# A change to a kernel

A Trainium2 kernel in raw Bass. Each change is traced through the code before it is run; then its result is given, and at the end why.

## The inputs

From the reference program:

~~~python
D_MODEL = 2048
BATCH = 1
SEQ = 256
DEPTH = 2
DEC_BATCH = 8
DEC_SEQ = 8
PAST_LEN = 2048
PAGE_SIZE = 128
M_HEADS = 8
M_DQK = D_MODEL // (2 * M_HEADS)
M_DV = D_MODEL // M_HEADS
M_CHUNK = 64
GATE_CAP = 15.0
H_DK = 128
H_HEADS = D_MODEL // H_DK
H_DV = D_MODEL // H_HEADS
H_FDIM = H_HEADS * H_DK
H_CHUNK = 32
FF_DIM = -(-8 * D_MODEL // (3 * 256)) * 256
N_MLSTM = (DEPTH + 1) // 2
N_HGRN = DEPTH // 2
M_IN = 2 * M_HEADS * M_DQK + 2 * M_HEADS * M_DV + 2 * M_HEADS
H_IN = 2 * H_FDIM + 2 * H_HEADS * H_DV
EPS = 1e-6
kernel_name = 'hybrid_mlstm_hgrn2_step'
_drawn_inputs = setup_inputs
def setup_inputs(seed: int = 0) -> dict:
    key = jax.random.key(seed)
    ks = jax.random.split(key, 24)
    nrm = jax.random.normal
    f32 = jnp.float32
    return {
        'x_prompt': nrm(ks[0], (BATCH, SEQ, D_MODEL), f32),
        'x_sample': nrm(ks[1], (DEC_BATCH, DEC_SEQ, D_MODEL), f32),
        'state_mlstm_C': 0.5 * nrm(ks[2], (N_MLSTM, DEC_BATCH, M_HEADS, M_DQK, M_DV), f32),
        'state_mlstm_n': jnp.abs(nrm(ks[3], (N_MLSTM, DEC_BATCH, M_HEADS, M_DQK), f32)),
        'state_mlstm_m': nrm(ks[4], (N_MLSTM, DEC_BATCH, M_HEADS), f32),
        'state_hgrn_S': 0.5 * nrm(ks[5], (N_HGRN, DEC_BATCH, H_HEADS, H_DK, H_DV), f32),
        'norm_mix_g': 1.0 + 0.02 * nrm(ks[6], (DEPTH, D_MODEL), f32),
        'norm_ffn_g': 1.0 + 0.02 * nrm(ks[7], (DEPTH, D_MODEL), f32),
        'norm_final_g': 1.0 + 0.02 * nrm(ks[8], (D_MODEL,), f32),
        'mlstm_w_in': nrm(ks[9], (N_MLSTM, D_MODEL, M_IN), f32) * D_MODEL ** -0.5,
        'mlstm_b_gates': jnp.concatenate([0.1 * nrm(ks[10], (N_MLSTM, M_HEADS), f32),
                                          3.0 + 3.0 * jax.random.uniform(ks[11], (N_MLSTM, M_HEADS), f32)], axis=-1),
        'mlstm_head_norm_g': 1.0 + 0.02 * nrm(ks[12], (N_MLSTM, M_HEADS * M_DV), f32),
        'mlstm_w_out': nrm(ks[13], (N_MLSTM, M_HEADS * M_DV, D_MODEL), f32) * (M_HEADS * M_DV) ** -0.5,
        'hgrn_w_in': nrm(ks[14], (N_HGRN, D_MODEL, H_IN), f32) * D_MODEL ** -0.5,
        'hgrn_lower_bounds': 0.1 * nrm(ks[15], (DEPTH, H_FDIM), f32),
        'hgrn_g_norm_g': 1.0 + 0.02 * nrm(ks[16], (N_HGRN, H_HEADS * H_DV), f32),
        'hgrn_w_out': nrm(ks[17], (N_HGRN, H_HEADS * H_DV, D_MODEL), f32) * (H_HEADS * H_DV) ** -0.5,
        'ffn_w_up': nrm(ks[18], (DEPTH, D_MODEL, 2 * FF_DIM), f32) * D_MODEL ** -0.5,
        'ffn_w_down': nrm(ks[19], (DEPTH, FF_DIM, D_MODEL), f32) * FF_DIM ** -0.5,
    }
def setup_inputs(seed=0):
    import zlib
    import numpy as np
    out = dict(_drawn_inputs(seed))
    spreads = {}
    factors = {'norm_final_g': 8.181,
     'mlstm_head_norm_g': 3.888,
     'hgrn_g_norm_g': 21.439,
     'norm_ffn_g': 2.93}
    for name, (base, spread) in spreads.items():
        noise = np.random.default_rng([zlib.crc32(name.encode()), seed]).standard_normal(out[name].shape)
        drawn = base * np.exp(spread * noise) if base else spread * noise
        out[name] = __import__('jax').numpy.asarray(drawn.astype(out[name].dtype))
    for name, factor in factors.items():
        out[name] = (out[name] * factor).astype(out[name].dtype)
    return out
~~~

## The kernel

This version passes the check below. Parts that the changes do not touch are left out, as marked.

~~~python
from contextlib import ExitStack
import concourse.bass as bass
from concourse import mybir
P = 128
D = 2048
KT = D // P
TP = 256
NB, TB = 8, 8
TS = NB * TB
T = TP + TS
ROW_GROUPS = 4
TW = T + TS
MH, MDV = 8, 256
# ... lines 14 to 21 left out
FAR = 1e30
# ... lines 23 to 28 left out
class Phase:
    def __init__(self, name, base, iters, per, k, ring, raw_before, weights, rows, columns, banks=2):
        self.name, self.base, self.iters, self.per, self.k = name, base, iters, per, k
        self.ring, self.raw_before, self.weights, self.rows, self.columns = ring, raw_before, weights, rows, columns
# ... lines 33 to 45 left out
class FirstTiles(Phase):
    ORDER = (0, 1, 2, 3, 4, 5, (0, 1), (2, 3), 6, 7)
    def __init__(self, name, base, raw_before, weights):
        super().__init__(name, base, 1, len(self.ORDER), KT, 3, raw_before, weights, weights.rearrange("(k p) m -> p k m", p=P), None)
    def small(self, s):
        return isinstance(self.ORDER[s], tuple)
# ... lines 52 to 63 left out
def plan(w_m_in, w_m_out, w_h_in, w_h_out, w_up, w_down):
    phases, raw = [], [0, 0, 0, 0]
    def add(name, iters, per, k, weights, row0, columns, ring=4, banks=2):
        rows = weights.rearrange("(k p) m -> p k m", p=P)[:, row0:row0 + k, :]
        base = phases[-1].end if phases else 0
        phases.append(Phase(name, base, iters, per, k, ring, list(raw), weights, rows, columns, banks))
        for slot in range(ring):
            raw[slot] += iters * per // ring
    def project(name, weights):
        base = phases[-1].end
        phases.append(FirstTiles(name + "_first", base, list(raw), weights))
        for s in range(phases[-1].per):
            raw[phases[-1].slot(s)] += 1
        add(name, 2, 4, KT, weights, 0, [((8 + s) * P, 4 * P) for s in range(4)])
        phases[-1].first_tile = 8
    def ffn(layer):
        for g, (first, n) in enumerate(GROUPS):
# ... lines 81 to 83 left out
    q, k, v, o = 0, MH * P, 2 * MH * P, 2 * MH * P + MH * MDV
    add("m_in", MH, 6, KT, w_m_in, 0,
        [(k, P), (v, MDV), (v + P, MDV), (q, P), (o, MDV), (o + P, MDV)], ring=3)
# ... lines 87 to 92 left out
def need(engine, semaphore, value):
    if not isinstance(value, int) or value > 0:
        engine.wait_ge(semaphore, value)
def trunk(nc, x_prompt, x_sample, C_in, n_in, m_in, S_in, norm_mix_g, norm_ffn_g, norm_final_g,
# ... lines 97 to 102 left out
    with ExitStack() as ctx:
        ctx.enter_context(nc.allow_non_contiguous_dma(reason="64 stabilisers and 16 biases, one word each"))
        def sb(name, shape, dt=F32):
            return ctx.enter_context(nc.sbuf_tensor(name, shape, dt))
        def sem(name):
            return ctx.enter_context(nc.semaphore(name))
# ... lines 109 to 112 left out
        g_lo = sb("g_lo", [P, KT, T], F32R)
# ... lines 114 to 117 left out
        ones = sb("ones", [P, P])
        tree_mask = sb("tree_mask", [P, len(LEVELS), 3 * 32], I8)
        own_group = sb("own_group", [P, ROW_GROUPS, 32], I8)
        seq_mask = sb("seq_mask", [P, NB])
        half_mask = sb("half_mask", [P, 2])
# ... lines 123 to 129 left out
        eps_col = sb("eps_col", [P, 1])
        n_cols = sb("n_cols", [P, NB, MH])
        n_new = sb("n_new", [P, (NB + 1) * MH])
        gate_cols = sb("gate_cols", [P, 3, 3, MH])
        spread = sb("spread", [P, NB + TS])
        gate_bias = sb("gate_bias", [40, 2])
        m0 = sb("m0", [MH, NB])
# ... lines 137 to 142 stand in the diff
                self.at = at
            def __call__(self, *shape, parts=P):
                n = 1
                for d in shape:
                    n *= d
                assert self.at + n <= ARENA, (self.at, n)
                v = arena[0:parts, self.at:self.at + n]
                self.at += n
# ... lines 151 to 153 left out
        def group(g):
            return slice(32 * g, 32 * g + 32)
# ... lines 156 to 161 left out
        def packed(v):
            return v.rearrange("p (g w) -> p g w", g=4)
# ... lines 164 to 168 left out
        NROWS = T + NB + TS + TW
        R_DECAY, R_INTER, R_EM = T, T + NB, T + NB + TS
        top = Carve(ARENA - (TP + P + TS))
        penal = top(TP + P + TS)
        n_stage = penal[0:(NB + 1) * MH, 0:P]
        rows_main = g_hi[:, KT - 2:, :].rearrange("p a t -> p (a t)")[:, 0:R_EM]
        head_rows = g_lo[:, KT - 2, 0:P]
        carve = Carve()
        x_tok = carve(3, D)
        vec_rows = carve(P, parts=7 * KT)
        bound_rows = carve(P, parts=2 * KT)
        n_rows = carve(P, parts=TS)
# ... lines 181 to 185 left out
        sq_diag = square.rearrange("p a t -> p (a t)")[:, 0:TP + TS]
        tree = carve(len(LEVELS), P)
        row_pick, wg = carve(40), carve(KT, 2 * MH)
        assert carve.at <= ARENA - (TP + P + TS)
        gate_parts = sumsq
        carve = Carve()
        carve.at = 2 * TW + 2 * TW + 2 * T
        z_gate, t_gate, row_b = carve(T), carve(T), carve(T)
# ... lines 194 to 214 stand in the diff
        q_far = carve(SEG)
        at_q1 = carve.at - SEG - T + P
        q_across = arena[:, at_q1:at_q1 + 2 * (T - P)].rearrange("p (a s) -> p a s", a=2)[:, :, 0:SEG]
        hk, k0, hi_T = (carve(TW) for _ in range(3))
        k_exp = h_logf
        at_pairs = carve.at
        pairs = [carve(level_width(l)) for l in LEVELS]
# ... lines 222 to 228 left out
        S = carve(NB, P)
# ... lines 230 to 235 left out
        assert after_levels.at <= at_pairs + sum(level_width(l) for l in LEVELS)
        carve = Carve()
        fa, f_sig, f_full = carve(2, T), carve(2, T), carve(2, T)
        fu = carve(T)
        carve = Carve()
        y_tok = carve(3, D)
        y_T = carve(2, T)
        y_end = carve.at
        assert y_end <= ARENA - (TP + P + TS)
        bank = [ctx.enter_context(nc.psum_tensor(f"bank{i}", [P, 512], F32)) for i in range(8)]
        MX = bank[2:8]
# ... lines 247 to 251 left out
        squares_out = [v[:, 7:14, :].rearrange("p a t -> p (a t)")[:, half * D // 2:(half + 1) * D // 2]
                       for v in (g_hi, g_lo) for half in range(2)]
# ... lines 254 to 256 left out
        NEW_C, NEW_S = (0, 2, 3, 5), (0, 1, 2, 3)
        raw_landed = [sem(f"raw_landed{i}") for i in range(4)]
        passed = sem("passed")
        hi_done, lo_done = sem("hi_done"), sem("lo_done")
        gemm_done, evac_done = sem("gemm_done"), sem("evac_done")
        X_PARTS = ((0, 2), (2, 6), (6, 11), (11, KT))
        x_landed = [sem(f"x_landed{i}") for i in range(len(X_PARTS))]
        mix_landed, gains_landed, vectors_landed, wg_landed = (sem(n + "_landed") for n in ("mix", "gains", "vectors", "wg"))
        ones_ready, consts_ready, masks_ready = sem("ones_ready"), sem("consts_ready"), sem("masks_ready")
        x_turned, cols_turned, cols_kept = sem("x_turned"), sem("cols_turned"), sem("cols_kept")
        zeros_ready, wg_ready = sem("zeros_ready"), sem("wg_ready")
        x_kept_dve, x_kept_act = sem("x_kept_dve"), sem("x_kept_act")
        lb_diff, lb_exp = sem("lb_diff"), sem("lb_exp")
        gate_parts_done, gate_parts_kept, gates_done = sem("gate_parts_done"), sem("gate_parts_kept"), sem("gates_done")
        rows_hi, rows_ready = sem("rows_hi"), sem("rows_ready")
        gates_scaled, gates_capped, gates_summed, gates_exp = sem("gates_scaled"), sem("gates_capped"), sem("gates_summed"), sem("gates_exp")
        sq_cols_ready, sq_diag_ready = sem("sq_cols_ready"), sem("sq_diag_ready")
        rows_turned, rows_kept, m_stored = sem("rows_turned"), sem("rows_kept"), sem("m_stored")
        x_done, x_hi_done, x_sq_done, x_lo_done = sem("x_done"), sem("x_hi_done"), sem("x_sq_done"), sem("x_lo_done")
        sumsq_ready, sum_done, rstd_ready = sem("sumsq_ready"), sem("sum_done"), sem("rstd_ready")
        m_row, m_turned, m_kept, m_expo, m_weights = sem("m_row"), sem("m_turned"), sem("m_kept"), sem("m_expo"), sem("m_weights")
        m_den, m_ratio, m_oturned = sem("m_den"), sem("m_ratio"), sem("m_oturned")
# ... lines 279 to 285 stand in the diff
        g_gsig, g_scaled = sem("g_gsig"), sem("g_scaled")
        g_fsig, g_f, g_logf = sem("g_fsig"), sem("g_f"), sem("g_logf")
        g_sums, g_exps = sem("g_sums"), sem("g_exps")
        g_diff, g_pairexp = [sem(f"g_diff{i}") for i in range(3)], [sem(f"g_pairexp{i}") for i in range(3)]
        g_pair, g_keys, g_turned, g_levels = sem("g_pair"), sem("g_keys"), sem("g_turned"), sem("g_levels")
        g_ikept, g_kkept, g_ihalf, g_o, g_rstd, g_oturned = (sem("g_" + n) for n in ("ikept", "kkept", "ihalf", "o", "rstd", "oturned"))
        g_Sp = sem("g_Sp")
        g_S, g_full, g_hi_done, g_gated = sem("g_S"), sem("g_full"), sem("g_hi_done"), sem("g_gated")
        S_landed, S_stored = sem("S_landed"), sem("S_stored")
        f_a, f_sig_done, f_hidden = sem("f_a"), sem("f_sig_done"), sem("f_hidden")
        y_gained, y_turned, y_kept = sem("y_gained"), sem("y_turned"), sem("y_kept")
        y_scaled_dve, y_scaled_act, y_stored = sem("y_scaled_dve"), sem("y_scaled_act"), sem("y_stored")
# ... lines 298 to 304 left out
        def load_tile(sp, ph, it, s):
            n = ph.base + it * ph.per + s
            base, step = ph.columns[s]
            column = base + it * step if isinstance(it, int) else sp.snap(base + it * step)
            freed = n - 3 + 1
            need(sp, lo_done, 2 * freed if isinstance(it, int) else sp.snap(2 * freed))
            if not isinstance(it, int):
# ... lines 312 to 314 left out
        def half_of(ph, s, half):
            return slice(half * ph.blocks(s) * P // 2, (half + 1) * ph.blocks(s) * P // 2)
# ... lines 317 to 327 left out
        def split_low(dve, ph, it, s, parts=(0, 1)):
            n = ph.base + it * ph.per + s
            for half in parts:
                part = half_of(ph, s, half)
                dve.wait_ge(hi_done, 2 * n + half + 1)
                dve.tensor_tensor(split_into(w_lo, h_lo, ph, s)[:, part], raw[:, ph.slot(s), part],
                                  split_into(w_hi, h_hi, ph, s)[:, part].bitcast(F32), ALU.subtract).then_inc(lo_done, 1)
# ... lines 335 to 345 left out
        def small_tile(pe, ph, s, outs):
            pe.wait_ge(lo_done, 2 * (ph.base + s + 1))
            for t, out in enumerate(outs):
                for i in range(2):
                    c = slice((2 * i + t) * P, (2 * i + t + 1) * P)
# ... lines 351 to 353 left out
                    pe.matmul(out, tile_hi, g_lo[:, k, :], start=False, stop=False)
# ... lines 355 to 373 left out
        def x_tile_dve(dve, r, j, parity, first):
            if NORM_GAIN[r] is not None:
                dve.wait_ge(x_hi_done, r * KT + j + 1)
                dve.scalar_tensor_tensor(h_lo[:, bass.ds(j, 1), :], x[:, bass.ds(j, 1), :],
                                         gains[:, bass.ds(NORM_GAIN[r] + j, 1)],
                                         h_hi[:, bass.ds(j, 1), :].bitcast(F32),
                                         ALU.mult, ALU.subtract).then_inc(x_lo_done, 1)
# ... lines 381 to 391 left out
        def norm_pe(pe, r):
            pe.wait_ge(sumsq_ready, (r + 1) * KT)
            pe.matmul(MX[5][:, 0:T], ones[:, :], sumsq, start=True, stop=True).then_inc(sum_done, 1)
# ... lines 395 to 442 left out
        def _(pool):
# ... lines 444 to 447 left out
            pool.affine_select(out=ident[:, :], in_=ones[:, :], pattern=[[-1, P]], compare_op=ALU.is_equal,
                               fill=0.0, base=0, channel_multiplier=1).then_inc(ones_ready, 1)
# ... lines 450 to 462 left out
            pool.affine_select(out=penal[:, 0:TP], in_=penal[:, 0:TP], pattern=[[1, TP]], compare_op=ALU.is_ge,
                               fill=FAR, base=0, channel_multiplier=-1)
# ... lines 465 to 467 left out
            pool.affine_select(out=tail, in_=tail, pattern=[[TB, NB], [1, TB]], compare_op=ALU.is_ge,
                               fill=FAR, base=0, channel_multiplier=-1)
            pool.affine_select(out=seq_mask[:, :], in_=seq_mask[:, :], pattern=[[-TB, NB]], compare_op=ALU.is_ge,
                               fill=0.0, base=0, channel_multiplier=1)
            starts = [[-80, 2], [-32, 2], [-TB, 2]]
            pool.affine_select(out=quarters, in_=quarters, pattern=starts, compare_op=ALU.is_ge,
                               fill=0.0, base=0, channel_multiplier=1)
            pool.drain()
            pool.affine_select(out=quarters, in_=quarters, pattern=[[-step, n] for step, n in starts], compare_op=ALU.is_ge,
                               fill=0.0, base=TB - 1, channel_multiplier=-1)
            pool.affine_select(out=seq_mask[:, :], in_=seq_mask[:, :], pattern=[[TB, NB]], compare_op=ALU.is_ge,
                               fill=0.0, base=TB - 1, channel_multiplier=-1)
            pool.affine_select(out=tail, in_=tail, pattern=[[-TB, NB], [0, TB]], compare_op=ALU.is_ge,
                               fill=FAR, base=0, channel_multiplier=1)
# ... lines 482 to 488 left out
            levels = [(tree[:, i, :].rearrange("p (n h r) -> p n h r", h=2, r=l)[:, :, 1, :], P // (2 * l), l)
                      for i, l in enumerate(LEVELS[1:])]
# ... lines 491 to 495 left out
            for v, n, l in levels:
                pool.affine_select(out=v, in_=v, pattern=[[-2 * l, n], [0, l]], compare_op=ALU.is_ge,
                                   fill=0.0, base=0, channel_multiplier=1)
            pool.affine_select(out=diag, in_=diag, pattern=[[-1, P]], compare_op=ALU.is_equal,
                               fill=0.0, base=0, channel_multiplier=1)
            pool.affine_select(out=own_group[:, :, :], in_=own_group[:, :, :], pattern=[[-32, ROW_GROUPS], [0, 32]],
                               compare_op=ALU.is_ge, fill=0.0, base=0, channel_multiplier=1)
            pool.drain()
            for v, n, l in levels:
                pool.affine_select(out=v, in_=v, pattern=[[2 * l, n], [0, l]], compare_op=ALU.is_ge,
                                   fill=0.0, base=l - 1, channel_multiplier=-1)
            pool.affine_select(out=own_group[:, :, :], in_=own_group[:, :, :], pattern=[[32, ROW_GROUPS], [0, 32]],
                               compare_op=ALU.is_ge, fill=0.0, base=31, channel_multiplier=-1)
            pool.drain()
            for j in range(1, ROW_GROUPS):
# ... lines 511 to 516 left out
            pool.affine_select(out=sample, in_=sample, pattern=[[0, len(LEVELS)], [0, 32]], compare_op=ALU.is_ge,
                               fill=0.0, base=TS - 1, channel_multiplier=-1).then_inc(masks_ready, 1)
# ... lines 519 to 521 left out
            pool.dma_start(m_prompt[0].rearrange("a h -> h a"), row_m[0:MH, TP - 1:TP]).then_inc(m_stored, 16)
            pool.dma_start(m_out[0].rearrange("b h -> h b"), row_m[0:MH, TP + TB - 1:T:TB]).then_inc(m_stored, 16)
            pool.wait_ge(m_stored, 32)
            def store_C(h):
                pool.wait_ge(m_C1, h + 1)
                apart(pool)
                at = h
                pool.dma_start(C_dst[bass.ds(at, 1)], C).then_inc(C_stored, 16)
                pool.dma_start(C_prompt[0, 0, bass.ds(at, 1)], C_p).then_inc(C_stored, 16)
# ... lines 531 to 537 left out
            pool.dma_start(n_out[0].rearrange("b h c -> (b h) c"), n_stage[0:TS, :]).then_inc(n_stored, 16)
            pool.dma_start(n_prompt[0, 0], n_stage[TS:TS + MH, :]).then_inc(n_stored, 16)
# ... lines 540 to 542 left out
            def store_S(h):
                pool.wait_ge(g_S, h + 1)
                apart(pool)
                at = h
                pool.dma_start(S_dst[bass.ds(at, 1)], S).then_inc(S_stored, 16)
                pool.dma_start(S_prompt[0, 0, bass.ds(at, 1)], S_p).then_inc(S_stored, 16)
# ... lines 549 to 555 left out
        def _(act):
# ... lines 557 to 574 left out
            for at, out in enumerate(squares_out):
                b, half = divmod(at, 2)
                last = act.activation(out, x_tok[:, b, half * D // 2:(half + 1) * D // 2], ACT.Square,
                                      accum_out=sq_cols[:, at:at + 1])
# ... lines 579 to 581 left out
            def gate_rows():
# ... lines 583 to 590 left out
                act.activation(t_gate[32:32 + MH], t_gate[32:32 + MH], ACT.Ln, bias=ones[32:32 + MH, 0:1]).then_inc(gates_capped, 1)
# ... lines 592 to 595 left out
                act.activation(rows8[:, R_EM:R_EM + TP], row_m[0:MH, 0:TP], ACT.Exp, scale=-1.0)
                act.activation(in_quarters(rows8[:, R_EM + TP:]), packed(row_m[0:MH, TP:T]), ACT.Exp, scale=-1.0)
# ... lines 598 to 601 left out
            def m2(h):
                act.wait_ge(m_turned, h + 1)
                need(act, m_C1, h)
                act.activation(k_tok, MX[2][:, 0:3 * P].rearrange("p (a b) -> p a b", a=3), ACT.Copy)
                act.wait_ge(m_expo, h + 1)
                act.activation(spread[:, :], MX[0][:, T:T + NB + TS], ACT.Copy).then_inc(m_kept, 1)
                act.activation(att[:, 0:TP + P], att[:, 0:TP + P], ACT.Exp, scale=-1.0)
                act.activation(in_quarters(att[:, TP + P:]), in_quarters(att[:, TP + P:]), ACT.Exp, scale=-1.0).then_inc(m_weights, 1)
# ... lines 610 to 616 stand in the diff
                act.wait_ge(m_den, h + 1)
                for b in range(3):
                    last = act.activation(hs_tok[:, b, :], NUMERATORS[b][:, 0:MDV], ACT.Square, accum_out=sums[:, b:b + 1])
                last.then_inc(m_sq, 1)
                act.wait_ge(m_ratio, h + 1)
                act.activation(m_rs, sums, ACT.Ln, scale=1.0 / MDV, bias=eps_col[:, :])
                act.drain()
                act.activation(m_rs, m_rs, ACT.Exp, scale=-0.5).then_inc(m_rstd, 1)
# ... lines 625 to 647 left out
            def keep_y(j, parity):
# ... lines 649 to 651 left out
                at = j * P if isinstance(j, int) else act.snap(j * P)
                act.activation(y_tok[:, 0:2, bass.ds(at, P)], tile[:, 0:TP].rearrange("p (b c) -> p b c", b=2), ACT.Copy)
                act.activation(y_tok[0:TS, 2:3, bass.ds(at, P)],
                               tile[0:TS, TP:TP + P].rearrange("p (b c) -> p b c", b=1), ACT.Copy).then_inc(y_kept, 1)
# ... lines 656 to 673 left out
            def ffn(layer, r_in, r_out):
                pairs = 0
                for g, (first, n) in enumerate(GROUPS):
# ... lines 677 to 815 left out
        def _(dve):
# ... lines 817 to 831 left out
            for j in range(KT):
                dve.wait_ge(x_hi_done, j + 1)
                need(dve, x_kept_act, (j + 1) // 2)
                dve.scalar_tensor_tensor(h_lo[:, j, :], TURNED[j % 5][:, 0:T], gains[:, j:j + 1], h_hi[:, j, :].bitcast(F32),
                                         ALU.mult, ALU.subtract).then_inc(x_lo_done, 1)
# ... lines 837 to 848 left out
            dve.scalar_tensor_tensor(raw[0:TS, 3, :], x_tok[0:TS, 2, :], 1.0, x_tok[0:TS, 2, :], ALU.mult, ALU.mult,
                                     accum_out=sq_cols[0:TS, 4:5])
# ... lines 851 to 856 left out
            for b, n in enumerate((P, P, TS)):
# ... lines 858 to 860 left out
            def gate_rows():
# ... lines 862 to 864 left out
                for v, fill in ((sum_restart, 0.0), (max_restart, -FAR)):
                    dve.memset(v[0:MH, 0:1], fill)
                    dve.memset(v[0:MH, TP:T:TB], fill)
                dve.wait_ge(cols_turned, 2)
                dve.tensor_copy(bound_cols[:, 2:4, :], bank[3][:, 0:2 * KT].rearrange("p (l k) -> p l k", l=2))
                dve.tensor_copy(n_cols[:, :, :], bank[3][:, 2 * KT:2 * KT + TS].rearrange("p (b h) -> p b h", b=NB))
# ... lines 871 to 881 left out
                for l in range(2):
                    last = dve.tensor_tensor(bound_cols[:, l, :], bound_cols[:, 2 + l, :], bounds[:, 0, :], ALU.subtract)
# ... lines 884 to 897 left out
                dve.tensor_tensor(row_a[0:MH, 0:T], row_a[0:MH, 0:T], row_b[0:MH], ALU.subtract)
                dve.drain()
                dve.tensor_copy(row_m[0:MH], row_a[0:MH, 0:T])
                dve.tensor_copy(row_a[0:MH, T:TW], row_a[0:MH, TP:T])
                dve.drain()
                dve.tensor_scalar(row_m[0:MH, 0:1], row_a[0:MH, 0:1], 0.0, None, ALU.max)
                dve.tensor_tensor(row_m[0:MH, TP:T:TB], row_a[0:MH, TP:T:TB], m0[:, :], ALU.max)
                dve.drain()
                M = rows8[:, 0:T]
                dve.tensor_tensor_scan(M, max_restart[0:MH], row_m[0:MH], 0.0, ALU.add, ALU.max)
                dve.drain()
                M_seq = M[:, TP:T].rearrange("p (b t) -> p b t", b=NB)
                M_end = M_seq[:, :, TB - 1:TB]
                dve.tensor_tensor(row_m[0:MH], row_b[0:MH], M, ALU.add)
                dve.tensor_scalar(row_w[0:MH, 0:TP], row_a[0:MH, 0:TP], M[:, TP - 1:TP], None, ALU.subtract)
                dve.tensor_tensor(row_w[0:MH, TP:T].rearrange("p (b t) -> p b t", b=NB),
                                  row_a[0:MH, TP:T].rearrange("p (b t) -> p b t", b=NB),
                                  M_end.to_broadcast((MH, NB, TB)), ALU.subtract)
                dve.tensor_tensor(row_w[0:MH, T:TW].rearrange("p (b t) -> p b t", b=NB),
                                  row_a[0:MH, T:TW].rearrange("p (b t) -> p b t", b=NB),
                                  M_end.to_broadcast((MH, NB, TB)), ALU.subtract)
                dve.tensor_tensor(rows8[:, R_DECAY:R_INTER], m0[:, :], M[:, TP + TB - 1:T:TB], ALU.subtract)
                dve.tensor_tensor(rows8[:, R_INTER:R_EM].rearrange("p (b t) -> p b t", b=NB),
                                  m0[:, :].rearrange("p (b a) -> p b a", a=1).to_broadcast((MH, NB, TB)), M_seq,
                                  ALU.subtract).then_inc(gates_summed, 1)
            def lower_bounds():
# ... lines 924 to 933 left out
                dve.tensor_tensor(bounds[:, 0, :], bounds[:, 0, :], bound_cols[:, 2, :], ALU.subtract)
                dve.drain()
                dve.tensor_scalar(bounds[:, 1, :], bounds[:, 0, :], -1.0, 1.0, ALU.mult, ALU.add)
            def keep_gate_columns():
                dve.wait_ge(rows_turned, 1)
                turned = MX[1][:, 0:3 * 3 * MH].rearrange("p (w b h) -> p w b h", w=3, b=3)
                dve.tensor_copy(gate_cols[:, :, :, :], turned).then_inc(rows_kept, 1)
                dve.wait_ge(rows_hi, 1)
# ... lines 942 to 948 stand in the diff
            def evac_scaled(out, b, scale=None, cols=slice(0, T)):
                src = bank[b][:, cols]
                if scale is None:
                    return dve.tensor_tensor(out, src, rstd[:, cols], ALU.mult)
                return dve.scalar_tensor_tensor(out, src, scale, rstd[:, cols], ALU.mult, ALU.mult)
            def evac_twice(out, b, scale=None):
                evac_scaled(out[:, 0:T], b, scale)
                return evac_scaled(out[:, T:TW], b, scale, slice(TP, T))
# ... lines 957 to 965 left out
            def m1(h):
                need(dve, m_turned, h)
                dve.tensor_scalar(head_rows, ones[:, :], head_of_row[:, bass.ds(h, 1)], None, ALU.mult).then_inc(m_row, 1)
            def m2(h):
                dve.wait_ge(m_turned, h + 1)
                for out, src, blk in ((slice(0, TP), slice(0, TP), 0), (slice(TP, TP + P), slice(P, TP), 1)):
                    dve.scalar_tensor_tensor(att[:, out], MX[0][:, src], gate_cols[:, 0, blk, bass.ds(h, 1)],
                                             penal[:, out], ALU.subtract, ALU.max)
                dve.scalar_tensor_tensor(in_quarters(att[:, TP + P:]), packed(MX[0][:, TP:T]), gate_cols[:, 0, 2, bass.ds(h, 1)],
                                         packed(penal[:, TP + P:]), ALU.subtract, ALU.max).then_inc(m_expo, 1)
# ... lines 976 to 982 stand in the diff
                dve.tensor_copy(n_head.rearrange("p (b a) -> p b a", a=1), n_cols[:, :, bass.ds(h, 1)])
                dve.tensor_tensor(one_by_one(q_old), by_group(qT[:, TP:T]), by_group(spread[:, NB:]), ALU.mult).then_inc(m_qw, 1)
            def m5(h):
                dve.wait_ge(m_scores, h + 1)
# ... lines 987 to 996 stand in the diff
                    b = sequence(g, u)
                    last = dve.scalar_tensor_tensor(C[:, b, :], C[:, b, :], spread[:, b:b + 1],
                                                    MX[NEW_C[g]][:, u * MDV:(u + 1) * MDV], ALU.mult, ALU.add)
                return last
            def m6(h):
                dve.wait_ge(m_num, h + 1)
                for b in range(3):
                    last = dve.tensor_copy(den[:, b:b + 1], NUMERATORS[b][:, MDV:MDV + 1])
# ... lines 1005 to 1008 left out
                dve.tensor_tensor(den.rearrange("p (b a) -> p b a", a=1), den.rearrange("p (b a) -> p b a", a=1),
                                  gate_cols[:, 2, :, bass.ds(h, 1)], ALU.max)
# ... lines 1011 to 1020 left out
                for b in range(3):
                    last = dve.tensor_scalar(hs_tok[:, b, :], NUMERATORS[b][:, 0:MDV], den_inv[:, b:b + 1], None, ALU.mult)
                last.then_inc(m_hs, 1)
                dve.wait_ge(m_new0, h + 1)
                need(dve, C_stored, 32 * h)
                dve.tensor_copy(C_p, MX[4][:, 0:MDV])
                dve.tensor_copy(n_new[:, bass.ds(h + NB * MH, 1)], MX[4][:, MDV:MDV + 1])
                dve.tensor_tensor(n_kept.rearrange("p (b a) -> p b a", a=1), n_cols[:, :, bass.ds(h, 1)],
                                  spread[:, 0:NB].rearrange("p (b a) -> p b a", a=1), ALU.mult)
                dve.drain()
                dve.tensor_tensor(n_new[:, 0:NB * MH].rearrange("p (b h) -> p b h", b=NB)[:, :, bass.ds(h, 1)],
                                  n_kept.rearrange("p (b a) -> p b a", a=1),
                                  MX[4][:, MDV + 8:MDV + 8 + NB].rearrange("p (b a) -> p b a", a=1), ALU.add).then_inc(m_Cp, 1)
            def m7(h):
                dve.wait_ge(m_oturned, h + 1)
                dve.wait_ge(m_sig, h + 1)
                for i in range(2):
                    dve.scalar_tensor_tensor(g_hi[:, bass.ds(h * 2 + i, 1), :], M_TURNED[i][:, 0:T].rearrange("p (a t) -> p a t", a=1),
                                             gains[:, bass.ds(GAIN_M + i + h * 2, 1)], oT[:, i:i + 1, :], ALU.mult, ALU.mult)
                for i in range(2):
# ... lines 1041 to 1051 stand in the diff
                new_C(2)
                new_C(3).then_inc(m_C1, 1)
            def m_body(it, before):
                for s in range(6):
                    split_low(dve, M_IN, it, s)
                    if s == 0:
                        m_evac(before, 5)
                        m6(before)
# ... lines 1060 to 1084 left out
            def x_evac(ph, r, it, s):
# ... lines 1086 to 1091 left out
                if r is not None:
                    dve.wait_ge(evac_done, ph.base + n + 1)
                    dve.sem_inc(x_done, 1)
                    x_tile_dve(dve, r, j, s % 2, isinstance(j, int) and j == 0)
# ... lines 1096 to 1139 left out
            def ffn(layer, r_in, previous, behind_first=None):
                for g, (first, n) in enumerate(GROUPS):
                    up, down = by_name[f"up{layer}{g}"], by_name[f"down{layer}{g}"]
                    pairs = layer * (FF // P) + first
                    def evac(it, s):
# ... lines 1145 to 1159 left out
                        dve.tensor_tensor(g_lo[:, bass.ds(pair, 1), :], f_full[:, u:u + 1, :],
                                          g_hi[:, bass.ds(pair, 1), :].bitcast(F32), ALU.subtract).then_inc(f_hidden, 1)
# ... lines 1162 to 1177 left out
            def m_end0():
                dve.wait_ge(m_stored, 32)
# ... lines 1180 to 1195 left out
            def keep_normalisers():
                dve.wait_ge(n_turned, 1)
                dve.tensor_copy(n_stage, MX[0][0:(NB + 1) * MH, 0:P]).then_inc(n_done, 1)
# ... lines 1199 to 1312 left out
            def h10(h):
                dve.wait_ge(g_hi_done, h + 1)
                dve.tensor_tensor(g_lo[:, bass.ds(h, 1), :], h_y.rearrange("p (a t) -> p a t", a=1),
                                  g_hi[:, bass.ds(h, 1), :].bitcast(F32), ALU.subtract).then_inc(g_gated, 1)
# ... lines 1317 to 1388 left out
            for part in range(2):
                c = slice(part * D // 2, (part + 1) * D // 2)
                if part == 1:
                    dve.wait_ge(y_kept, KT)
                for b, n in ((0, P), (2, TS)):
# ... lines 1394 to 1396 left out
        def _(pe):
# ... lines 1398 to 1411 left out
            for j in range(KT):
                if j == X_PARTS[1][0]:
                    multiply_zeros(8, bank[1])
                for q, (j0, j1) in enumerate(X_PARTS):
# ... lines 1416 to 1423 left out
                for b, n in enumerate((P, P, TS)):
# ... lines 1425 to 1430 left out
            def gate_products(first, end):
# ... lines 1432 to 1435 left out
                for k in range(first, end):
                    last = pe.matmul(MX[0][32 * (k % 4):32 * (k % 4) + 2 * MH, 0:T], wg[:, k, :], x[:, k, :], start=(k < 4), stop=(k >= KT - 4),
                                     skip_group_check=True)
                return last
            def beside_second_tile(k):
# ... lines 1441 to 1445 left out
                if k == 11:
                    pe.wait_ge(sq_diag_ready, 1)
                    for b, n in enumerate((P, P, TS)):
                        last = pe.matmul(MX[5][:, b * P:b * P + n], ones[:, :], sq_diag[:, b * P:b * P + n], start=True, stop=True)
# ... lines 1450 to 1453 left out
                    pe.transpose(bank[3][:, 2 * KT:2 * KT + TS], n_rows, ident[0:TS, 0:TS])
# ... lines 1455 to 1480 left out
                turn(2, vT[:, 0, :])
                turn(3, vT[:, 1, :]).then_inc(m_vturned, 1)
            def m4(h):
                pe.wait_ge(m_expo, h + 1)
                pe.wait_ge(evac_done, M_IN.base + 6 * h + 4)
                pe.matmul(MX[0][:, 0:TP], kT[:, 0:P], qT[:, 0:TP], start=True, stop=True)
                pe.matmul(MX[0][:, TP:TP + P], kT[:, P:TP], qT[:, P:TP], start=True, stop=True)
                pe.matmul(MX[0][:, TP + P:TP + P + TS], kT[:, TP:TW], qT[:, TP:T], start=True, stop=True).then_inc(m_scores, 1)
# ... lines 1489 to 1496 stand in the diff
                pe.wait_ge(C_landed, 16 * (h + 1))
                for u in range(2):
                    for g in range(ROW_GROUPS):
                        pe.matmul(MX[5][group(g), 0:MDV], old_queries(q_old, g, u), C[:, 2 * g + u, :],
                                  start=(u == 0), stop=(u == 1), skip_group_check=True)
                for u in range(2):
                    for g in range(ROW_GROUPS):
                        pe.matmul(MX[5][group(g), MDV:MDV + 1], old_queries(q_old, g, u), n_head[:, 2 * g + u:2 * g + u + 1],
                                  start=False, stop=(u == 1), skip_group_check=True)
# ... lines 1506 to 1522 stand in the diff
                for i in range(2):
                    c = slice(i * P, (i + 1) * P)
                    for b in range(2):
                        pe.transpose(M_TURNED[i][:, b * P:(b + 1) * P], hs_tok[:, b, c], ident[:, :])
                    last = pe.transpose(M_TURNED[i][:, TP:TP + P].rearrange("p (u g r) -> p u g r", u=2, g=4), hs_tok[:, 2, c], picked_first)
                last.then_inc(m_oturned, 1)
                pe.wait_ge(m_vhalf, h + 1)
                need(pe, m_C1, h)
                new_C().then_inc(m_new1, 1)
# ... lines 1532 to 1551 left out
            def turn_y(j, parity):
                pe.wait_ge(y_gained, j + 1)
                need(pe, y_kept, j - 1)
                for b, n in enumerate((P, P, TS)):
                    last = pe.transpose(MX[parity][0:n, b * P:(b + 1) * P], y_T[:, parity, b * P:b * P + n], ident[:, :])
                last.then_inc(y_turned, 1)
            def x_phase(ph, before_k, first_tile=0):
# ... lines 1559 to 1561 left out
                for s in range(first_tile, 4):
                    products(pe, ph, 0, s, g_hi, g_lo, before_k if s == 0 else between(0, s))
                with pe.Fori(1, ph.iters) as it:
                    for s in range(4):
                        products(pe, ph, it, s, g_hi, g_lo, between(it, s))
            def ffn(layer, r_in):
                for g, (first, n) in enumerate(GROUPS):
# ... lines 1569 to 1580 left out
            def first_rest(ph, gated, states_new, heads, small_outs):
                pe.wait_ge(gated, heads)
                for s in (4, 5):
                    products(pe, ph, 0, s, g_hi, g_lo, None, s % 2)
# ... lines 1585 to 1587 left out
                for s in (8, 9):
                    products(pe, ph, 0, s, g_hi, g_lo, None, s % 2)
            products(pe, M_FIRST, 0, 0, g_hi, g_lo, None, 0)
            m6(MH - 1)
            for s in range(1, 4):
                products(pe, M_FIRST, 0, s, g_hi, g_lo, None, s % 2)
            first_rest(M_FIRST, m_gated, m_C1, MH, [MX[i][:, 0:T] for i in (1, 4, 0, 2)])
            x_phase(M_OUT, None)
            pe.transpose(MX[0][0:(NB + 1) * MH, 0:P], n_new[:, :], ident[:, :]).then_inc(n_turned, 1)
            ffn(0, 1)
            def near_products(li, left, right):
                for b in range(near_width(li) // 32):
                    for j in range(ROW_GROUPS if b < 2 else 2):
                        c = slice(b * P + 32 * j, b * P + 32 * j + 32)
                        last = pe.matmul(LEVEL[li][group(j), 32 * b:32 * b + 32], left[:, c], right[:, c], start=True, stop=True)
                return last
            def turn_values(h):
# ... lines 1605 to 1609 left out
                for b, src in enumerate((k_last, k0[:, P:TP], k0[:, TP:TW])):
                    pe.transpose(K_TURNED[:, b * P:(b + 1) * P], src, ident[:, :])
                pe.matmul(ACROSS, k0[:, 0:P], q_across, start=True, stop=True).then_inc(g_turned, 1)
            def by_columns(h):
                pe.wait_ge(g_pair, h + 1)
                for a in range(2):
                    for j in range(2):
                        pe.matmul(FAR_LEVEL[group(j), a * SEG:(a + 1) * SEG], k_far[:, a, 32 * j:32 * j + 32],
                                  q0[:, a * P + SEG:(a + 1) * P], start=True, stop=True)
                for b in range(2):
                    for j in (0, 2):
                        c = b * P + 32 * j
                        pe.matmul(LEVEL[0][group(j), 32 * b:32 * b + 32], pairs[0][:, c:c + 32], pairs[0][:, c + 32:c + 64],
# ... lines 1623 to 1627 left out
                for u in range(2):
                    for g in range(ROW_GROUPS):
                        last = pe.matmul(OLD[group(g)], old_queries(hq_old, g, u), S[:, 2 * g + u, :],
                                         start=(u == 0), stop=(u == 1), skip_group_check=True)
                last.then_inc(g_levels, 1)
            def h7(h):
# ... lines 1634 to 1636 left out
                pe.matmul(out[:, 0:P], scores[:, 0:P], i_tok[:, 0, :], start=False, stop=True, skip_group_check=True)
                pe.matmul(out[:, P:TP], scores[:, P:TP], i_tok[:, 1, :], start=False, stop=False, skip_group_check=True)
                pe.matmul(out[:, P:TP], scores_far, i_tok[:, 0, :], start=False, stop=True, skip_group_check=True)
                pe.matmul(out[:, TP:TP + P], scores[:, TP:], i_tok[:, 2, :], start=False, stop=True, skip_group_check=True)
                for b in range(2):
                    pe.matmul(MX[4][:, 0:P], hk_tok[:, b, :], i_tok[:, b, :], start=(b == 0), stop=(b == 1))
                for g in range(ROW_GROUPS):
                    last = pe.matmul(MX[NEW_S[g]][:, 0:2 * P], hk_tok[group(g), 2, :], i_half[group(g), :], start=True, stop=True)
# ... lines 1645 to 1668 left out
            pe.wait_ge(masks_ready, 1)
# ... lines 1670 to 1673 left out
            def last_heads(tile, k):
                at = (tile, k)
# ... lines 1676 to 1718 left out
~~~

## The check

Each version is built for the chip and then run in the instruction-level simulator with its race detector on. The run must end, and the outputs must be finite and agree with the reference within bounds. A version can fail by a data race, a semaphore race, a deadlock, NaN or inf, wrong values, a read of memory that it has not written, or a refusal by the build. The simulator fills memory that was never written with NaN and refuses most reads of bytes that still belong to an earlier tile.

## Change 1, to the kernel above

~~~diff
--- before.py
+++ after.py
@@ -137,6 +137,11 @@
         head_of_row = sb("head_of_row", [P, MH])
         GAIN_MIX, GAIN_FFN, GAIN_FINAL, GAIN_M, GAIN_H = (0, KT), (2 * KT, 3 * KT), 4 * KT, 5 * KT, 6 * KT
         ARENA = 9392
+        VW = MDV + 2
+        PARTS_AT, PARTS = 4976, 2 * (3 * VW + 3 * P + TP + 2 * P) + 2 * MDV + NB
+        with ExitStack() as same_place:
+            same_place.enter_context(nc.sbuf_tensor("below_parts", [P, PARTS_AT], F32))
+            parts = same_place.enter_context(nc.sbuf_tensor("parts", [P, PARTS], F32R))
         arena = sb("arena", [P, ARENA])
         class Carve:
             def __init__(self, at=0):
@@ -194,21 +199,30 @@
         row_a, row_w = carve(TW), carve(TW)
         sum_restart, max_restart = carve(T), carve(T)
         rows8 = carve(NROWS, parts=MH)
+        carve.at = 5730
+        row_m = carve(T)
         carve = Carve()
         kT, qT = carve(TW), carve(T)
         vT, oT = carve(2, TW), carve(2, T)
         k_tok = carve(3, P)
-        v_tok = carve(3, MDV + 1)
-        wk = carve(3, P)
-        v_half = carve(2 * MDV)
         att = carve(TP + 2 * P)
         C_p = carve(MDV)
         hs_tok = carve(3, MDV)
         n_kept, n_head = carve(NB), carve(NB)
         den, den_inv, den_inv2, sums, m_rs = (carve(3) for _ in range(5))
-        row_m = carve(T)
         q_old = carve(2 * (P + TB))
-        assert carve.at <= ARENA - (TP + P + TS), carve.at
+        assert carve.at <= PARTS_AT, carve.at
+        assert PARTS_AT + PARTS <= ARENA - (TP + P + TS), PARTS
+        v_hi, v_lo = (parts[:, i * 3 * VW:(i + 1) * 3 * VW].rearrange("p (a b) -> p a b", a=3) for i in range(2))
+        in_parts_at = 6 * VW
+        wk_hi, wk_lo = (parts[:, in_parts_at + i * 3 * P:in_parts_at + (i + 1) * 3 * P].rearrange("p (a b) -> p a b", a=3)
+                        for i in range(2))
+        in_parts_at += 6 * P
+        att_hi, att_lo = (parts[:, in_parts_at + i * (TP + 2 * P):in_parts_at + (i + 1) * (TP + 2 * P)] for i in range(2))
+        in_parts_at += 2 * (TP + 2 * P)
+        v_half_lo = parts[:, in_parts_at:in_parts_at + 2 * MDV]
+        seq_mask_r = parts[:, in_parts_at + 2 * MDV:]
+        v_half_hi = g_lo[:, KT - 2:, :].rearrange("p a t -> p (a t)")[:, P:P + 2 * MDV]
         C = raw[:, 3, :].rearrange("p (b v) -> p b v", b=NB)
         carve = Carve()
         hf, hg, hg_sig, hq, h_logf, hA, q_exp, q0 = (carve(T) for _ in range(8))
@@ -279,7 +293,7 @@
         m_wk, m_vturned, m_vkept, m_qw = sem("m_wk"), sem("m_vturned"), sem("m_vkept"), sem("m_qw")
         m_scores, m_att, m_num, m_hs = sem("m_scores"), sem("m_att"), sem("m_num"), sem("m_hs")
         m_sq, m_sig, m_rstd, m_gated = sem("m_sq"), sem("m_sig"), sem("m_rstd"), sem("m_gated")
-        m_new0, m_new1, m_vhalf = sem("m_new0"), sem("m_new1"), sem("m_vhalf")
+        m_new0, m_new1, m_vhalf, m_vlo = sem("m_new0"), sem("m_new1"), sem("m_vhalf"), sem("m_vlo")
         m_Cp, m_C0, m_C1 = sem("m_Cp"), sem("m_C0"), sem("m_C1")
         C_landed, C_stored = sem("C_landed"), sem("C_stored")
         n_turned, n_done, n_stored = sem("n_turned"), sem("n_done"), sem("n_stored")
@@ -610,7 +624,7 @@
             def m4(h):
                 act.wait_ge(m_vturned, h + 1)
                 for i in range(2):
-                    last = act.activation(v_tok[:, :, i * P:(i + 1) * P],
+                    last = act.activation(v_hi[:, :, i * P:(i + 1) * P],
                                           MX[2 + i][:, 0:3 * P].rearrange("p (a b) -> p a b", a=3), ACT.Copy)
                 last.then_inc(m_vkept, 1)
             def m6(h):
@@ -942,7 +956,11 @@
                 dve.tensor_tensor(rows_main[32:32 + MH], rows8[:, 0:R_EM], rows_main[0:MH].bitcast(F32),
                                   ALU.subtract).then_inc(rows_ready, 1)
                 dve.drain()
-                dve.memset(v_tok[:, :, MDV:MDV + 1], 1.0)
+                dve.wait_ge(masks_ready, 1)
+                dve.tensor_copy(seq_mask_r, seq_mask[:, :])
+                for v, fill in ((v_hi, 1.0), (v_lo, 0.0)):
+                    for c, value in ((MDV, fill), (MDV + 1, 0.0)):
+                        dve.tensor_scalar(v[:, :, c:c + 1], ones[:, 0:3].rearrange("p (a b) -> p a b", b=1), value, None, ALU.mult)
                 dve.memset(att[:, TP + P:], 0.0)
                 dve.memset(q_old, 0.0)
                 dve.drain()
@@ -976,7 +994,11 @@
             def m3(h):
                 dve.wait_ge(m_kept, h + 1)
                 for blk in range(3):
-                    last = dve.tensor_scalar(wk[:, blk, :], k_tok[:, blk, :], gate_cols[:, 1, blk, bass.ds(h, 1)], None, ALU.mult)
+                    dve.tensor_scalar(wk_hi[:, blk, :], k_tok[:, blk, :], gate_cols[:, 1, blk, bass.ds(h, 1)], None, ALU.mult)
+                dve.drain()
+                for blk in range(3):
+                    last = dve.scalar_tensor_tensor(wk_lo[:, blk, :], k_tok[:, blk, :], gate_cols[:, 1, blk, bass.ds(h, 1)],
+                                                    wk_hi[:, blk, :].bitcast(F32), ALU.mult, ALU.subtract)
                 last.then_inc(m_wk, 1)
             def m4(h):
                 dve.drain()
@@ -987,10 +1009,23 @@
                 dve.wait_ge(m_weights, h + 1)
                 dve.tensor_tensor(att[:, 0:TP + P], att[:, 0:TP + P], MX[0][:, 0:TP + P], ALU.mult)
                 dve.tensor_tensor(in_quarters(att[:, TP + P:]), in_quarters(att[:, TP + P:]),
-                                  packed(MX[0][:, TP + P:TP + P + TS]), ALU.mult).then_inc(m_att, 1)
+                                  packed(MX[0][:, TP + P:TP + P + TS]), ALU.mult)
+                dve.drain()
+                dve.tensor_copy(att_hi, att)
+                dve.drain()
+                dve.tensor_tensor(att_lo, att, att_hi.bitcast(F32), ALU.subtract).then_inc(m_att, 1)
                 dve.wait_ge(m_vkept, h + 1)
-                for u in range(2):
-                    last = dve.tensor_scalar(v_half[:, u * MDV:(u + 1) * MDV], v_tok[:, 2, 0:MDV], half_mask[:, u:u + 1], None, ALU.mult)
+                if isinstance(h, int):
+                    dve.wait_ge(m_stored, 32)
+                for i in range(2):
+                    last = dve.tensor_tensor(v_lo[:, :, i * P:(i + 1) * P], MX[2 + i][:, 0:3 * P].rearrange("p (a b) -> p a b", a=3),
+                                             v_hi[:, :, i * P:(i + 1) * P].bitcast(F32), ALU.subtract)
+                last.then_inc(m_vlo, 1)
+                dve.drain()
+                for v_part, v in ((v_half_hi, v_hi), (v_half_lo, v_lo)):
+                    for u in range(2):
+                        last = dve.tensor_scalar(v_part[:, u * MDV:(u + 1) * MDV], v[:, 2, 0:MDV].bitcast(F32),
+                                                 half_mask[:, u:u + 1], None, ALU.mult)
                 last.then_inc(m_vhalf, 1)
             def new_C(g):
                 for u in range(2):
@@ -1041,11 +1076,11 @@
                     dve.scalar_tensor_tensor(oT[:, i, :], M_TURNED[i][:, 0:T], gains[:, bass.ds(GAIN_M + i + h * 2, 1)], oT[:, i, :],
                                              ALU.mult, ALU.mult)
                 dve.drain()
+                dve.wait_ge(m_new1, h + 1)
                 for i in range(2):
                     last = dve.tensor_tensor(g_lo[:, bass.ds(h * 2 + i, 1), :], oT[:, i:i + 1, :],
                                              g_hi[:, bass.ds(h * 2 + i, 1), :].bitcast(F32), ALU.subtract)
                 last.then_inc(m_gated, 1)
-                dve.wait_ge(m_new1, h + 1)
                 new_C(0)
                 new_C(1).then_inc(m_C0, 1)
             def m8(h):
@@ -1489,8 +1524,14 @@
             picked_first = ident[:, :].rearrange("p (g u r) -> p u g r", g=4, u=2)
             picked = ident[:, :].rearrange("p (g r) -> p g r", g=4)[:, :, 0:PICKED]
             def new_C():
-                for g in range(ROW_GROUPS):
-                    last = pe.matmul(MX[NEW_C[g]][:, 0:2 * MDV], wk[group(g), 2, :], v_half[group(g), :], start=True, stop=True)
+                for i, (keys, values) in enumerate(((wk_hi, v_half_hi), (wk_hi, v_half_lo), (wk_lo, v_half_hi))):
+                    for g in range(ROW_GROUPS):
+                        last = pe.matmul(MX[NEW_C[g]][:, 0:2 * MDV], keys[group(g), 2, :], values[group(g), :],
+                                         start=(i == 0), stop=(i == 2))
+                return last
+            def in_parts(out, left, right, columns, start, stop, skip=False):
+                for i, (a, b) in enumerate(((left[0], right[0]), (left[0], right[1]), (left[1], right[0]))):
+                    last = pe.matmul(out, a[:, columns], b, start=start and i == 0, stop=stop and i == 2, skip_group_check=skip)
                 return last
             def old_states(h):
                 pe.wait_ge(m_qw, h + 1)
@@ -1506,17 +1547,19 @@
             def m5(h):
                 old_states(h)
                 pe.wait_ge(m_att, h + 1)
-                pe.wait_ge(m_vkept, h + 1)
-                pe.matmul(MX[2][:, 0:MDV + 1], att[:, 0:P], v_tok[:, 0, :], start=True, stop=True)
-                pe.matmul(MX[3][:, 0:MDV + 1], att[:, P:TP], v_tok[:, 0, :], start=True, stop=False)
-                pe.matmul(MX[3][:, 0:MDV + 1], att[:, TP:TP + P], v_tok[:, 1, :], start=False, stop=True)
-                pe.matmul(MX[5][:, 0:MDV + 1], att[:, TP + P:], v_tok[:, 2, :], start=False, stop=True,
-                          skip_group_check=True).then_inc(m_num, 1)
+                pe.wait_ge(m_vlo, h + 1)
+                weights = (att_hi, att_lo)
+                values = [(v_hi[:, blk, :], v_lo[:, blk, :]) for blk in range(3)]
+                in_parts(MX[2][:, 0:VW], weights, values[0], slice(0, P), True, True)
+                in_parts(MX[3][:, 0:VW], weights, values[0], slice(P, TP), True, False)
+                in_parts(MX[3][:, 0:VW], weights, values[1], slice(TP, TP + P), False, True)
+                in_parts(MX[5][:, 0:VW], weights, values[2], slice(TP + P, TP + 2 * P), False, True, True).then_inc(m_num, 1)
                 need(pe, m_gated, h)
                 pe.wait_ge(m_wk, h + 1)
-                for b in range(2):
-                    pe.matmul(MX[4][:, 0:MDV + 1], wk[:, b, :], v_tok[:, b, :], start=(b == 0), stop=(b == 1))
-                pe.matmul(MX[4][:, MDV + 8:MDV + 8 + NB], wk[:, 2, :], seq_mask[:, :], start=True, stop=True).then_inc(m_new0, 1)
+                for blk in range(2):
+                    in_parts(MX[4][:, 0:VW], (wk_hi[:, blk, :], wk_lo[:, blk, :]), values[blk], slice(0, P), blk == 0, blk == 1)
+                pe.matmul(MX[4][:, MDV + 8:MDV + 8 + NB], wk_hi[:, 2, :], seq_mask_r, start=True, stop=False)
+                pe.matmul(MX[4][:, MDV + 8:MDV + 8 + NB], wk_lo[:, 2, :], seq_mask_r, start=False, stop=True).then_inc(m_new0, 1)
             def m6(h):
                 pe.wait_ge(m_hs, h + 1)
                 pe.wait_ge(m_Cp, h + 1)
~~~

### Trace

**Step 1. The hunks.**
1. `VW` = 258. `parts` is an F32R tensor of `PARTS` words placed over `arena` from word `PARTS_AT` = 4976.
2. `row_m` gets a fixed place, 5730. `v_tok`, `wk` and `v_half` leave the carve. `v_hi/lo`, `wk_hi/lo`, `att_hi/lo`, `v_half_lo` and `seq_mask_r` go into `parts`; `v_half_hi` goes into `g_lo` rows 14 and 15.
3. New semaphore `m_vlo`.
4. ACT `m4` writes `v_hi`.
5. `keep_gate_columns` waits on `masks_ready`, fills `seq_mask_r`, and fills columns 256 and 257 of both v parts.
6. DVE `m3` writes `wk_hi`, then `wk_lo`.
7. DVE `m5` writes `att_hi/lo`, `v_lo` (from MX[2], MX[3]) and both halves; one wait on `m_stored`.
8. DVE `m7` moves the `m_new1` wait above the `g_lo` write.
9. PE `new_C` and `m5` use three products per old product that they change, and two for the mask product.

**Step 2. Sizes.** `PARTS` = 2·(774+384+256+256)+512+8 = 3860. The pieces are v 1548, wk to 2316, att to 3340, `v_half_lo` to 3852, and mask 3852..3860. The end is 4976+3860 = 8836, against 9392−448 = 8944. The carve runs kT, qT 704; vT, oT 2112; k_tok 2496; att 3008; C_p 3264; hs_tok 4032; 16 and 15 words to 4063; q_old 4335, which is below 4976. Both asserts hold. The two temporary tensors take 8836 words and are released before `arena` takes 9392, so peak space does not grow. 4976·4 = 19904 bytes is a multiple of 64.

**Step 3. Does `row_m` collide with anything at 5730?** Before the change the carve reached 2112+384+771+384+512+512+256+768+16+15 = 5730, so the address is unchanged. The gate carve is 2176 + 960 + 768 + 640 + 776 = 5320, so `rows8` ends below it. `row_m` is words 754..1074 of `parts`: it lies under `v_hi` block 2 columns 238..257 and the first 300 words of `v_lo`.

**Step 4. Early writes over `row_m`.** The Pool DMAs read `row_m` columns 255 and 263, 271, 279 … 319. The constant columns of `keep_gate_columns` fall at `parts` words 772, 773 (`row_m` 18, 19) and 1030, 1031 (`row_m` 276, 277). None is a column that a DMA reads. ACT's exponentials read columns 18 and 276; their results are in the `R_EM` rows, which feed `gate_cols[:, 2]`, and DVE has waited `rows_turned` first. ACT `m4(0)` writes `row_m` 0..17 only. The rest, `v_lo` columns 0..255, is written in DVE `m5` after `dve.wait_ge(m_stored, 32)`, which closes the DMA read for head 0.

**Step 5. Is that wait met for the first head?** It is guarded by `isinstance(h, int)`. `m_body(it, before)` takes a previous head, so head 0 appears to be traced with an integer, though its call is left out. Pool raises `m_stored` to 32 through two DMAs issued after the gates and before `store_C`; nothing printed makes them depend on head 0's `m_vlo`. No cycle follows.

**Step 6. Other early tenants of `parts`.** `rows8` is 4544..5320. The constant at 4976+256 is `rows8` column 688, in the `R_EM` rows, already transposed. ACT's `v_hi` writes begin at column 432, beyond the 392 columns that the hi/lo split reads. The first carve (`x_tok`, `tree`, `wg`) also lies below. `tree` is Pool's scratch, and `masks_ready` on Pool's last printed mask operation is waited before `seq_mask_r` at 8828 is written. `wg` is consumed before the gate rows exist. The precise places in lines 181 to 185 are left out.

**Step 7. `v_half_hi` in `g_lo`.** Rows 14 and 15 flatten to 640 words. `head_rows` takes 0..128 and `v_half_hi` 128..640, so they are disjoint. DVE `m7(7)` writes rows 14 and 15 as its product; would that destroy operands of `new_C`? `dve.wait_ge(m_new1, h + 1)` now precedes that write. PE raises `m_new1` in `m6(h)` after `m_vhalf` h+1 and `m_C1` h, neither of which waits on `m_gated` h+1. PE needs `m_gated` h only in `m5(h)`, and after the last head in `first_rest`, behind `m6(MH - 1)`, so no circle arises.

**Step 8. Reuse across heads, say h = 3.** `att_hi/lo` are rewritten after DVE had `m_num` for head 2. `v_lo` is rewritten after `m_new0` in `m6(2)`. The halves are rewritten after `m_new1` in `m7(2)`. `wk` is rewritten after `m_kept` 4, which ACT gives after `m_C1` 3, itself behind `m_new1` 3. ACT's `v_hi` follows `m_vturned` 4, on PE after `new_C` of head 2, which had waited `m_vhalf`. MATMULs complete in program order, so that count covers the earlier PE reads. The same waits serve head 7.

**Step 9. PSUM reads.** The new `v_lo` subtract reads MX[2] and MX[3]. ACT has finished with them (`m_vkept`), and PE overwrites them only after `m_vlo`, carried by the last subtract. The removed PE wait on `m_vkept` is implied, since DVE waited on it first. Each subtract has one PSUM input, as the Trainium skill's PSUM page demands.

**Step 10. Accumulation flags.** MX[2]: `start` on the first of three, `stop` on the last. MX[3]: six products, started once. MX[4]: six products over columns 0..257, then a new group at 264..271; its `start` clears the bank's bits only after the first group is complete. The PSUM page says clearing touches bits and leaves data, so the first result stays. MX[5]: `old_states` started it; column 257 has its bit clear, so the first product overwrites and the later ones add. `new_C` opens four groups in four separate banks (MX 0, 2, 3, 5), each over 512 columns, one bank.

**Step 11. Values.** Each operand but the mask is hi plus lo with lo·lo dropped. The one-column is 1 in `v_hi` and 0 in `v_lo`, and the padding column is 0, so the denominator in column 256 is unchanged. `att` is fully defined: the zero fill and the quarters remain, and the copy covers all 512 columns. Dependent DVE pairs have a `drain` between them: `wk_hi` to `wk_lo`, att to `att_hi` to `att_lo`, `v_lo` to its half. Every new F32R operand is written through an F32R view by arithmetic or copy.

**Step 12. Weighing.** No fault was found. The riskiest access is `v_lo` over the live `row_m`, closed by the `m_stored` wait; next is the constant fill between DMA-read columns, closed by the column numbers if overlap is judged by exact elements. The released tensor aliasing `arena` and F32R row-group products in the builder remain smaller risks. The forecast is a pass.

Verdict before the run: it passes the check (chance of passing: 75 in 100).

### Result

The version passed the check. It also gave the right result on a Trainium2 chip.

## Why change 1 passed

A near version failed with a data race:

~~~text
RaceCondition: Single-core race (core 0)
WRITE(parts) without proper synchronization with prior op READ(arena) that updates m_stored to 32, but this WRITE only waited on m_stored >= 0. The prior op is SDMA packets on SWDGE queue 0 (qPoolDynamic) engines 8,9,10,11,12,13,14,15 (#7 on engine 0).
Prior Instruction I-1140 :  PL DMACopy out=[dt.float32@out_8_dram_set:[[1, 8], [8, 8], [1, 1]]] in=[dt.float32@arena_set+5993:[[9392, 8], [8, 8], [1, 1]]] queue=qPoolDynamic mode=Copy oob_is_err=True cce_op=AluOpType.bypass single_packet=False ant_dge_precooked=False  update:S[m_stored]+=16
[cut]
~~~

From that version to this one:

~~~diff
--- before.py
+++ after.py
@@ -1016,4 +1016,6 @@
                 dve.tensor_tensor(att_lo, att, att_hi.bitcast(F32), ALU.subtract).then_inc(m_att, 1)
                 dve.wait_ge(m_vkept, h + 1)
+                if isinstance(h, int):
+                    dve.wait_ge(m_stored, 32)
                 for i in range(2):
                     last = dve.tensor_tensor(v_lo[:, :, i * P:(i + 1) * P], MX[2 + i][:, 0:3 * P].rearrange("p (a b) -> p a b", a=3),
~~~

The easiest place to break is the memory under `v_lo`. `row_m` is fixed by `carve.at = 5730`, so it covers words 754 to 1073 of `parts`. The Pool DMAs read its column 255 (`parts` word 1009) and columns 263, 271 … 319 (words 1017, 1025 … 1073). `v_lo` starts at word 774: columns 0 to 255 of block 0 are words 774 to 1029, and block 1 starts at word 1032. Those writes hit every word the DMAs read.

Only head 0 can meet the DMAs, and there `dve.wait_ge(m_stored, 32)` holds DVE until both have completed. The DMA page of the Trainium skill makes the full completion count the sign that a DMA is done.

The near version lacks just that wait. Its message names the read at `arena_set+5993`, which is 5730 + 263, the `m_out` store, and a write to `parts` that "only waited on m_stored >= 0". The writing instruction is not printed. It is likely one of the two `v_lo` subtractions: both overlap that read, the first at words 1033 to 1073, the second at 1017 and 1025.

The trace in hindsight. The forecast was right. Step 4 decided it: it put `v_lo` over the live `row_m` and closed it with the `m_stored` wait, the very line whose absence the near version's message reports. Step 5 rested on a guess that head 0 is traced with an integer; its call is left out. The passing run shows that the guarded wait is in the program for that head and makes no deadlock. Step 6 rested partly on left-out lines for the exact places of the early buffers. The run also settles the doubts of step 12 for the checker: the constants at `row_m` columns 18, 19, 276 and 277 raise no race, and the build accepts the aliased F32R tensor and the row-group products.

To carry over. When a change lays a new buffer over memory that a DMA still reads, map both to words and find the first engine write that overlaps; it must be ordered after the DMA's completion, for instance by its engine's wait on the full completion count or through another engine that has waited for it.
